# A change to a kernel

A Trainium2 kernel in raw Bass. Each change is traced through the code before it is run; then its result is given, and at the end why.

## The inputs

From the reference program:

~~~python
D_MODEL = 2048
BATCH = 1
SEQ = 512
DEPTH = 1
DEC_BATCH = 8
DEC_SEQ = 8
PAST_LEN = 4096
PAGE_SIZE = 128
CONV_DIM = D_MODEL
CONV_WIDTH = 3
GLA_HEADS = 4
GLA_DK_TOT = D_MODEL // 2
GLA_DV_TOT = D_MODEL
GLA_DK = GLA_DK_TOT // GLA_HEADS
GLA_DV = GLA_DV_TOT // GLA_HEADS
GLA_RANK = 16
GLA_TAU = 16.0
GLA_CHUNK = 64
NORM_EPS = 1e-6
SPLITS = (D_MODEL, D_MODEL, CONV_DIM, CONV_DIM, CONV_DIM, CONV_DIM,
          GLA_DK_TOT, GLA_DK_TOT, GLA_DV_TOT, GLA_DV_TOT, GLA_RANK)
IN_WIDTH = 2 * D_MODEL + 4 * CONV_DIM + 2 * GLA_DK_TOT + 2 * GLA_DV_TOT + GLA_RANK
kernel_name = "hybrid_shortconv_gla_step"
_drawn_inputs = setup_inputs
def setup_inputs(seed: int = 0) -> dict:
    key = jax.random.key(seed)
    ks = jax.random.split(key, 16)
    f32 = jnp.float32
    x_prompt = jax.random.normal(ks[0], (BATCH, SEQ, D_MODEL), f32)
    x_sample = jax.random.normal(ks[1], (DEC_BATCH, DEC_SEQ, D_MODEL), f32)
    state_conv = jax.random.normal(ks[2], (DEPTH, DEC_BATCH, CONV_WIDTH - 1, CONV_DIM), f32)
    state_gla = 0.5 * jax.random.normal(ks[3], (DEPTH, DEC_BATCH, GLA_HEADS, GLA_DK, GLA_DV), f32)
    norm_g = 1.0 + 0.02 * jax.random.normal(ks[4], (DEPTH, D_MODEL), f32)
    w_in = jax.random.normal(ks[5], (DEPTH, D_MODEL, IN_WIDTH), f32) * D_MODEL ** -0.5
    conv_w = jax.random.normal(ks[6], (DEPTH, CONV_WIDTH, CONV_DIM), f32) * CONV_WIDTH ** -0.5
    w_alpha2 = jax.random.normal(ks[7], (DEPTH, GLA_RANK, GLA_DK_TOT), f32) * GLA_RANK ** -0.5
    b_alpha = 0.01 * jax.random.normal(ks[8], (DEPTH, GLA_DK_TOT), f32)
    gla_norm_g = 1.0 + 0.02 * jax.random.normal(ks[9], (DEPTH, GLA_DV), f32)
    w_branch_a = jax.random.normal(ks[10], (DEPTH, CONV_DIM, D_MODEL), f32) * CONV_DIM ** -0.5
    w_branch_b = jax.random.normal(ks[11], (DEPTH, GLA_DV_TOT, D_MODEL), f32) * GLA_DV_TOT ** -0.5
    w_out = jax.random.normal(ks[12], (DEPTH, D_MODEL, D_MODEL), f32) * D_MODEL ** -0.5
    final_norm_g = 1.0 + 0.02 * jax.random.normal(ks[13], (D_MODEL,), f32)
    return {"x_prompt": x_prompt, "x_sample": x_sample, "state_conv": state_conv,
            "state_gla": state_gla, "norm_g": norm_g, "w_in": w_in, "conv_w": conv_w,
            "w_alpha2": w_alpha2, "b_alpha": b_alpha, "gla_norm_g": gla_norm_g,
            "w_branch_a": w_branch_a, "w_branch_b": w_branch_b, "w_out": w_out,
            "final_norm_g": final_norm_g}
def setup_inputs(seed=0):
    import zlib
    import numpy as np
    out = dict(_drawn_inputs(seed))
    spreads = {}
    factors = {'b_alpha': 8.0, 'gla_norm_g': 8.0, 'final_norm_g': 2.773}
    for name, (base, spread) in spreads.items():
        noise = np.random.default_rng([zlib.crc32(name.encode()), seed]).standard_normal(out[name].shape)
        drawn = base * np.exp(spread * noise) if base else spread * noise
        out[name] = __import__('jax').numpy.asarray(drawn.astype(out[name].dtype))
    for name, factor in factors.items():
        out[name] = (out[name] * factor).astype(out[name].dtype)
    return out
~~~

## The kernel

This version passes the check below. Parts that the changes do not touch are left out, as marked.

~~~python
from contextlib import ExitStack
import concourse.bass as bass
from concourse import mybir
ALU = mybir.AluOpType
ACT = mybir.ActivationFunctionType
AX_X = mybir.AxisListType.X
F32 = mybir.dt.float32
F32R = mybir.dt.float32r
U8 = mybir.dt.uint8
P = 128
EPS = 1e-6
TAU = 16.0
LEVELS = [64, 32, 16, 8, 4, 2, 1]
NLEVEL = len(LEVELS) + 1
STEPS = (["q"] * 2 + ["k"] * 2 + ["v"] * 4 + ["conv_c", "conv_x", "conv_b", "conv_g"] * 4
         + ["gla_gate"] * 4 + ["gate_a"] * 4 + ["gate_b"] * 4)
NSTEP = len(STEPS)
LAST_READER = {"q": "act", "k": "act", "v": "act", "conv_c": "act", "gate_a": "act", "gate_b": "act",
               "conv_x": "dve", "conv_b": "dve", "conv_g": "dve", "gla_gate": "dve"}
def hybrid_kernel(nc, x_prompt, x_sample, state_conv, state_gla, norm_g, w_in, conv_w, w_alpha2,
                  b_alpha, gla_norm_g, w_branch_a, w_branch_b, w_out, final_norm_g,
                  const_f32,
                  y_prompt, y_sample, new_conv_prompt, new_gla_prompt, new_conv_sample, new_gla_sample):
    D = x_prompt.shape[2]
    TP = x_prompt.shape[1]
    NS, LS = x_sample.shape[0], x_sample.shape[1]
    TS = NS * LS
    T = TP + TS
    H, DK, DV = state_gla.shape[2:]
    RANK = w_alpha2.shape[1]
    KT = D // P
    NT = TP // P
    KK, VV = DK // P, DV // P
    CH = KT // H
    UNIT = KT * P
    XA_STEP = 3
    SCALED_BY_DVE, SCALED_BY_ACT = (0, 1, 2), (3, 4)
    HALF = T // 2
    LAST = T - P
    S0 = P - TS
    NB = NT + NS
    assert (KT, NT, KK, VV, CH, TS, RANK) == (16, 4, 2, 4, 4, 64, 16)
# ... lines 43 to 54 left out
    za_d = nc.dram_tensor("za_d", [KT, P, 2, T], F32R, kind="Internal").ap()
    zb_d = nc.dram_tensor("zb_d", [KT, P, 2, T], F32R, kind="Internal").ap()
    gate_d = nc.dram_tensor("gate_d", [2, KT, P, T], F32, kind="Internal").ap()
    ma_d = nc.dram_tensor("ma_d", [KT, P, T], F32, kind="Internal").ap()
    ctx = ExitStack()
    with ctx:
# ... lines 61 to 63 left out
        ctx.enter_context(nc.sbuf_tensor("arena", [P, arena_bytes // 4], F32))
        size = {F32: 4, F32R: 4, U8: 1}
        cursor = {"at": base}
        def put(name, shape, dt):
            t = nc.alloc_sbuf_tensor_at(name, shape, dt, offset=cursor["at"])
            n = size[dt]
            for s in shape[1:]:
                n *= s
            cursor["at"] += (n + 31) // 32 * 32
            return t
        raw = [put(f"raw{n}", [P, UNIT], F32) for n in range(2)]
        w_hi = [put(f"w_hi{n}", [P, UNIT], F32R) for n in range(2)]
        w_lo = [put(f"w_lo{n}", [P, UNIT], F32R) for n in range(2)]
        ident = put("ident", [P, P], F32)
# ... lines 78 to 85 left out
        act_y = put("act_y", [P, KT, 2, T], F32R)
# ... lines 87 to 96 left out
        vec_rows = put("vec_rows", [P, P], F32)
# ... lines 98 to 111 left out
        s_prompt = put("s_prompt", [P, KK, DV], F32)
        z_tile = put("z_tile", [P, 2, T], F32R)
        u_tile = put("u_tile", [P, TP + 2 + NS * (LS + 2)], F32)
        ssq = put("ssq", [P, P], F32)
        rstd = put("rstd", [P, P], F32)
        decay_end = put("decay_end", [P, KK, NB], F32)
        w2h = put("w2h", [RANK, DK], F32)
        conv_tail = put("conv_tail", [P, CH, 2 * NS + 2], F32)
        cursor["at"] = max(cursor["at"], staging_end)
        lr_t = put("lr_t", [P, T], F32)
        cvec = put("cvec", [P, 64], F32)
        conv_state = put("conv_state", [P, KT, 2 * NS], F32)
        masks = put("masks", [P, NLEVEL, P], U8)
# ... lines 125 to 128 left out
        acc = [ctx.enter_context(nc.psum_tensor(f"acc{n}", [P, 1024], F32)) for n in range(2)]
        bank = ctx.enter_context(nc.psum_tensor("bank", [P, 4, 512], F32))
        A0 = 512 - HALF
        cbal, cconv, cgla = 0, 8, 8 + 3 * KT
        NVEC = cgla + VV
        G4 = 4
        NXT = (NT + 1) * (KT // G4)
        S = {}
        def sem(name):
            S[name] = ctx.enter_context(nc.semaphore(name))
            return S[name]
        const_in, ident_in, g_in = sem("const_in"), sem("ident_in"), sem("g_in")
        x_in = [sem(f"x_in{n}") for n in range(NT + 1)]
        raw_in = [sem(f"raw_in{n}") for n in range(2)]
        lr_zero = sem("lr_zero")
        hi_ready, lo_ready, unit_done = sem("hi_ready"), sem("lo_ready"), sem("unit_done")
        act_freed, dve_freed = sem("act_freed"), sem("dve_freed")
        act_self, dve_self, passed = sem("act_self"), sem("dve_self"), sem("passed")
        sq_done, eps_set, rms_in, x_scaled, vec_t, vec_ready, cst_t, cst_ready = (
            sem(n) for n in ("sq_done", "eps_set", "rms_in", "x_scaled", "vec_t", "vec_ready", "cst_t", "cst_ready"))
        xt_done, h_hi, h_lo = sem("xt_done"), sem("h_hi"), sem("h_lo")
        w2_in, logits, abs_done, neg_part, soft_part, cum_ready = (
            sem(n) for n in ("w2_in", "logits", "abs_done", "neg_part", "soft_part", "cum_ready"))
        eb_ready, qe_ready, kd_diff, kd_exp, kd_ready, kd_turned, kd_saved = (
            sem(n) for n in ("eb_ready", "qe_ready", "kd_diff", "kd_exp", "kd_ready", "kd_turned", "kd_saved"))
        lvl_diff, lvl_exp, lvl_ready, gram_done, lvl_merged = (
            sem(n) for n in ("lvl_diff", "lvl_exp", "lvl_ready", "gram_done", "lvl_merged"))
        v_turned, v_saved = sem("v_turned"), sem("v_saved")
# ... lines 157 to 176 left out
        START = 1
        block = ctx.enter_context(nc.Block())
        U_BODY = 1
        U_A = U_BODY + H * NSTEP
        U_B = U_A + KT
        U_O = U_B + KT
        U_END = U_O + KT
        act_upto = [sum(LAST_READER.get(k) == "act" for k in STEPS[:s + 1]) for s in range(NSTEP)]
        dve_upto = [sum(LAST_READER.get(k) == "dve" for k in STEPS[:s + 1]) for s in range(NSTEP)]
        ACT_PER, DVE_PER = act_upto[-1], dve_upto[-1]
        ACT0 = 1
        def wait_turn(eng, s, value):
            eng.wait_ge(s, value)
            eng.sem_inc(passed, 1)
        def load_unit(sp, u, src, par):
            if not isinstance(u, int) or u >= 2:
                wait_turn(sp, lo_ready, u - 1 + START)
            k, c = src.shape[1], src.shape[2]
            sp.dma_start(raw[par][:, :].rearrange("p (k c) -> p k c", k=k), src).then_inc(raw_in[par], 16)
        def round_hi(act, u, par, turns):
            act.wait_ge(raw_in[par], 16 * turns)
            if not isinstance(u, int) or u >= 2:
                act.wait_ge(unit_done, u - 1 + START)
            nc.scalar.activation(w_hi[par][:, :], raw[par][:, :], ACT.Copy).then_inc(hi_ready, 1)
        def subtract_lo(dve, u, par):
            dve.wait_ge(hi_ready, u + 1)
            nc.vector.tensor_tensor(w_lo[par][:, :], raw[par][:, :], w_hi[par][:, :].bitcast(F32),
                                    ALU.subtract).then_inc(lo_ready, 1)
        PASSES = ((0, 0), (0, 1), (1, 0))
        def channel_unit(pe, u, par, x, last_tile=None):
            pe.wait_ge(lo_ready, u + 1 + START)
            out = acc[par]
            for k in range(KT):
                if last_tile and k == KT - 1:
                    pe.wait_ge(*last_tile)
                for n, (a, b) in enumerate(PASSES):
                    w = (w_hi, w_lo)[a][par][:, k * P:(k + 1) * P]
                    for j in range(2):
                        mm = nc.tensor.matmul(out[:, A0 + j * HALF:A0 + (j + 1) * HALF], w,
                                              x[:, k, b, j * HALF:(j + 1) * HALF],
                                              start=(k == 0 and n == 0), stop=(k == KT - 1 and n == 2))
            mm.then_inc(unit_done, 1)
        def par_of(s):
            return (U_BODY + s) % 2
        def turns_of(i, u_lit, per):
            return (per // 2) * i + (u_lit // 2 + 1)
        @block.sync
        def _(sp):
            sp.dma_start(ident[:, :], const_f32[:, 0:P]).then_inc(ident_in, 16)
            sp.dma_start(x_rows[:, 0, :], x_prompt[0, 0:P, :]).then_inc(x_in[0], 16)
            sp.dma_start(g_rows[:, :], norm_g[0].partition_broadcast(P)).then_inc(g_in, 16)
            for t in range(1, NT):
                sp.dma_start(x_rows[:, t, :], x_prompt[0, t * P:(t + 1) * P, :]).then_inc(x_in[t], 16)
            sp.dma_start(x_rows[0:TS, NT, :], xs_rows).then_inc(x_in[NT], 16)
            sp.wait_ge(lr_zero, 1)
            sp.dma_start(raw[0][:, :].rearrange("p (k c) -> p k c", k=KT)[:, :, 0:RANK],
                         w_in_k[:, :, c_lr:c_lr + RANK]).then_inc(raw_in[0], 16)
            def step_src(i, s):
                kind = STEPS[s]
                n = s - STEPS.index(kind)
                if kind in ("q", "k"):
                    c = (c_q if kind == "q" else c_k) + n * P + i * DK
                    return w_in_k[:, :, bass.ds(c, P)]
                if kind == "v":
                    return w_in_k[:, :, bass.ds(i * DV + (c_v + n * P), P)]
                if kind.startswith("conv"):
                    n //= 4
                c0 = {"conv_c": c_cc, "conv_x": c_cx, "conv_b": c_cb, "conv_g": c_cg,
                      "gla_gate": c_gg, "gate_a": c_ga, "gate_b": c_gb}[kind]
                return w_in_k[:, :, bass.ds(i * (CH * P) + (c0 + n * P), P)]
            with sp.Fori(0, H) as i:
                for s in range(NSTEP):
                    load_unit(sp, i * NSTEP + (U_BODY + s), step_src(i, s), par_of(s))
            for u0, w in ((U_A, w_a_k), (U_B, w_b_k), (U_O, w_o_k)):
                with sp.Fori(0, KT // 2) as i:
                    for n in range(2):
                        load_unit(sp, i * 2 + (u0 + n), w[:, :, bass.ds(i * (2 * P) + n * P, P)], (u0 + n) % 2)
            for t in SCALED_BY_DVE:
                sp.wait_ge(y_dve, SCALED_BY_DVE.index(t) + 1)
                sp.dma_start(y_prompt[0, t * P:(t + 1) * P, :], resid[:, t, :]).then_inc(y_out_sp, 16)
            sp.wait_ge(y_out_sp, 16 * len(SCALED_BY_DVE))
        @block.gpsimd
        def _(pool):
            nc.gpsimd.memset(raw[0][:, :], 0.0).then_inc(lr_zero, 1)
            pool.dma_start(vec_rows[cbal:cbal + 8, :], b_alpha[0].rearrange("(k p) -> k p", p=P)).then_inc(const_in, 16)
            pool.dma_start(vec_rows[cconv:cconv + 3 * KT, :],
                           conv_w[0].rearrange("j (k p) -> (j k) p", p=P)).then_inc(const_in, 16)
# ... lines 264 to 266 left out
            pool.dma_start(reset[:, :], const_f32[:, P:P + T]).then_inc(const_in, 16)
            pool.dma_start(seq_sel[:, :], const_f32[:, P + T:P + T + NS]).then_inc(const_in, 16)
            mask_stage = mix_tile[:, :, :].rearrange("p a t -> p (a t)")[:, 0:NLEVEL * P]
            pool.dma_start(mask_stage, const_f32[:, P + T + NS:P + T + NS + NLEVEL * P]).then_inc(const_in, 16)
            pool.wait_ge(const_in, 16 * 7)
            pool.wait_ge(xt_done, NXT)
            pool.wait_ge(vec_ready, 1)
            pool.wait_ge(cst_ready, 1)
            def head(i, last):
                pool.dma_start(w2h[:, :], w_alpha2[0, :, bass.ds(i * DK, DK)]).then_inc(w2_in, 16)
                def load_state(j):
                    if j >= 2:
                        wait_turn(pool, st_out[j % 2], i * (8 * NS) + 16 * (j // 2))
                    pool.dma_start(states[:, j % 2, :, :],
                                   state_gla[0, j, bass.ds(i, 1), :, :].rearrange("h (k p) v -> p (h k) v", p=P)
                                   ).then_inc(st_in[j % 2], 16)
                def wait_z(m):
                    step = STEPS.index("conv_g") + 4 * m if m < 4 else STEPS.index("gla_gate") + m - 4
                    wait_turn(pool, dve_freed, i * DVE_PER + dve_upto[step] + START)
                load_state(0)
                load_state(1)
                for j in range(NS):
                    wait_turn(pool, seq_upd, i * NS + (j + 1))
                    pool.dma_start(new_gla_sample[0, j, bass.ds(i, 1), :, :].rearrange("h (k p) v -> p (h k) v", p=P),
                                   states[:, j % 2, :, :]).then_inc(st_out[j % 2], 16)
                    if j + 2 < NS:
                        load_state(j + 2)
                    if j in (2, 6):
                        n = j // 4
                        wait_z(n)
                        pool.dma_start(za_d[bass.ds(i * CH + n, 1)].rearrange("k p h t -> p (k h) t"),
                                       z_tile[:, :, :]).then_inc(z_out, 16)
                for n in (2, 3):
                    wait_z(n)
                    pool.dma_start(za_d[bass.ds(i * CH + n, 1)].rearrange("k p h t -> p (k h) t"),
                                   z_tile[:, :, :]).then_inc(z_out, 16)
                    if n == 2:
                        wait_turn(pool, chunk_state, i * NT + NT)
                        pool.dma_start(new_gla_prompt[0, 0, bass.ds(i, 1), :, :].rearrange("h (k p) v -> p (h k) v", p=P),
                                       s_prompt[:, :, :]).then_inc(sp_out, 16)
                for n in range(4):
                    wait_z(4 + n)
                    pool.dma_start(zb_d[bass.ds(i * CH + n, 1)].rearrange("k p h t -> p (k h) t"),
                                   z_tile[:, :, :]).then_inc(z_out, 16)
                    if n == 0:
                        wait_turn(pool, tail_saved, i + 1)
                        pool.dma_start(new_conv_prompt[0, 0, :, bass.ds(i * (CH * P), CH * P)],
                                       mix_tile[0:2, 0, 0:CH * P]).then_inc(tail_out, 16)
                        pool.dma_start(new_conv_sample[0, :, :, bass.ds(i * (CH * P), CH * P)].rearrange("s r d -> (s r) d"),
                                       mix_tile[2:2 + 2 * NS, 0, 0:CH * P]).then_inc(tail_out, 16)
                for n in range(8):
                    wait_turn(pool, act_freed, i * ACT_PER + (ACT0 + act_upto[STEPS.index("gate_a") + n]) + START)
                    pool.dma_start(gate_d[n // 4, bass.ds(i * CH + n % 4, 1)].rearrange("k p t -> p (k t)"),
                                   gate_tile[:, n % 2, :]).then_inc(gate_out[n % 2], 16)
                    if n == 0:
                        wait_turn(pool, z_out, i * 128 + 128)
                        wait_turn(pool, sp_out, i * 16 + 16)
                        wait_turn(pool, tail_out, i * 32 + 32)
                        wait_turn(pool, st_out[0], i * (8 * NS) + 8 * NS)
                        wait_turn(pool, st_out[1], i * (8 * NS) + 8 * NS)
                    if last and XA_STEP * n < KT:
                        k0, k1 = XA_STEP * n, min(XA_STEP * (n + 1), KT)
                        pool.dma_start(act_x[:, k0:k1, :, :].rearrange("p k h t -> p k (h t)"),
                                       za_d[k0:k1].rearrange("k p h t -> p k (h t)")).then_inc(xa_in, 16)
                wait_turn(pool, gate_out[0], i * 64 + 64)
                wait_turn(pool, gate_out[1], i * 64 + 64)
# ... lines 333 to 353 left out
            def next_b(i, n):
                wait_turn(pool, mix_lo, i * 2 + (n + 1))
                pool.dma_start(mix_tile[:, n, :], ma_d[bass.ds(i * 2 + (n + 2), 1)].rearrange("k p t -> p (k t)")
                               ).then_inc(ma_in[n], 16)
                pool.dma_start(gate_tile[:, n, :], gate_d[1, bass.ds(i * 2 + (n + 2), 1)].rearrange("k p t -> p (k t)")
                               ).then_inc(gate_in[n], 16)
# ... lines 360 to 363 left out
            for t in range(NT):
                pool.dma_start(resid[:, t, :], x_prompt[0, t * P:(t + 1) * P, :]).then_inc(resid_in, 16)
            pool.dma_start(resid[0:S0, NT, :], x_prompt[0, LAST:TP, :]).then_inc(resid_in, 16)
            pool.dma_start(resid[S0:P, NT, :], xs_rows).then_inc(resid_in, 16)
            pool.dma_start(gfin[:, :], final_norm_g.partition_broadcast(P)).then_inc(resid_in, 16)
# ... lines 369 to 375 left out
        def queries(tokens, l):
            if l == len(LEVELS):
                return tokens
            B = LEVELS[l]
            return tokens.rearrange("p (c n) -> p c n", n=2 * B)[:, :, B:2 * B]
        def prompt_blocks(t, n):
            return t[:, :, 0:TP].rearrange("p k (c n) -> p k c n", n=n)
        def sample_blocks(t, n):
            return t[:, :, TP:T].rearrange("p k (c n) -> p k c n", n=n)
        @block.scalar
        def _(act):
            A = nc.scalar.activation
            act.sem_inc(act_freed, START)
            def row_root(t):
                n = P if t < NT else TS
                act.wait_ge(x_in[t], 16)
                if t:
                    act.wait_ge(sq_done, t)
                A(w_lo[1][0:n, :], x_rows[0:n, t, :], ACT.Square,
                  accum_out=stat[0:n, t:t + 1]).then_inc(sq_done, 1)
                act.wait_ge(sq_done, t + 1)
                A(stat[0:n, 16 + t:17 + t], stat[0:n, t:t + 1], ACT.Sqrt, bias=eps[0:n, :], scale=1.0 / D
                  ).then_inc(rms_in, 1)
            act.wait_ge(eps_set, 1)
            row_root(0)
            row_root(1)
            round_hi(act, 0, 0, 1)
            for t in range(NT + 1):
                if t + 2 <= NT:
                    row_root(t + 2)
                n = P if t < NT else TS
                for g in range(KT // G4):
                    act.wait_ge(xt_done, t * (KT // G4) + g + 1)
                    A(act_y[:, g * G4:(g + 1) * G4, 0, t * P:t * P + n],
                      acc[g // 2][:, g % 2 * 512:g % 2 * 512 + G4 * n].rearrange("p (k t) -> p k t", k=G4),
                      ACT.Copy).then_inc(h_hi, 1)
            round_hi(act, 1, 1, 1)
            act.wait_ge(unit_done, 1 + START)
            A(lr_t[:, 0:TP], bank[:, 2, :], ACT.Copy)
            A(lr_t[:, TP:T], bank[:, 3, 0:TS], ACT.Copy).then_inc(act_freed, 1)
            with act.Fori(0, H) as i:
                for s, kind in enumerate(STEPS):
                    n = s - STEPS.index(kind)
                    u1 = i * NSTEP + (U_BODY + s + 1)
                    round_hi(act, u1, par_of(s + 1), turns_of(i, U_BODY + s + 1, NSTEP))
                    par = par_of(s)
                    out = acc[par][:, A0:A0 + T]
                    act.wait_ge(unit_done, i * NSTEP + (U_BODY + s + 1) + START)
                    if kind == "q":
                        A(qk[:, 0, n, :], out, ACT.Copy, scale=DK ** -0.5).then_inc(act_freed, 1)
                    if kind == "k":
                        A(qk[:, 1, n, :], out, ACT.Copy).then_inc(act_freed, 1)
                    if kind == "v":
                        if n < 2:
                            act.wait_ge(dve_freed, i * DVE_PER + START)
                        else:
                            act.wait_ge(v_turned, i * VV + (n - 1))
                        A(mix_tile[:, n % 2, :], out, ACT.Copy).then_inc(act_freed, 1)
                    if kind in ("conv_c", "conv_g", "gla_gate"):
                        act.wait_ge(dve_freed, i * DVE_PER + dve_upto[s - 1] + START)
                    if s == 8:
                        act.wait_ge(v_turned, i * VV + (VV - 1))
                    if kind == "conv_c":
                        A(mix_tile[:, 0, :], out, ACT.Copy).then_inc(act_freed, 1)
                    if kind == "conv_g":
                        A(mix_tile[:, 0, :], out, ACT.Sigmoid).then_inc(cg_sig, 1)
                    if kind == "gla_gate":
                        A(mix_tile[:, 1, :], out, ACT.Sigmoid).then_inc(cg_sig, 1)
                    if kind in ("conv_g", "gla_gate"):
                        m = n // 4 if kind == "conv_g" else 4 + n
                        act.wait_ge(z_f32, i * 8 + (m + 1))
                        if m:
                            act.wait_ge(z_out, i * 128 + 16 * m)
                        A(z_tile[:, 0, :], mix_tile[:, 1, :], ACT.Copy).then_inc(z_hi, 1)
                    if kind in ("gate_a", "gate_b"):
                        m = n if kind == "gate_a" else 4 + n
                        if m >= 2:
                            act.wait_ge(gate_out[m % 2], i * 64 + 16 * (m // 2))
                        else:
                            act.wait_ge(w2_in, i * 16 + 16)
                        A(gate_tile[:, m % 2, :], out, ACT.Sigmoid).then_inc(act_freed, 1)
                    if s == 1:
                        act.wait_ge(logits, i + 1)
                        for kk in range(KK):
                            ap = bank[:, 2 * kk:2 * kk + 2, :].rearrange("p b c -> p (b c)")[:, A0:A0 + T]
                            ins = A(dec[:, kk, :], ap, ACT.Abs, bias=cvec[:, bass.ds(i * KK + (cbal + kk), 1)])
# ... lines 462 to 474 left out
                    if s == 4:
                        act.wait_ge(kd_turned, i + 1)
                        A(kd_rows[:, 0:NT, :], bank[:, 0:2, :], ACT.Copy)
                        A(kd_rows[S0:P, NT, :], bank[S0:P, 2, 0:DK], ACT.Copy).then_inc(kd_saved, 1)
                    if s == 8:
                        act.wait_ge(v_saved, i * VV + VV)
                        A(v2[S0:P, 0, :], v_rows[S0:P, NT, :], ACT.Copy)
                        A(v2[0:TS, 0, :], v_rows[S0:P, NT, :], ACT.Copy).then_inc(v2_hi, 1)
                    if 8 <= s < 8 + len(LEVELS):
                        l = s - 8
                        act.wait_ge(lvl_diff, i * len(LEVELS) + (l + 1))
                        for half, sign in ((0, -1), (1, 1)):
                            B = LEVELS[l]
# ... lines 488 to 492 left out
                    if s == 16:
                        act.wait_ge(seq_mm, i * NS + NS)
                        act.wait_ge(lvl_merged, i * NLEVEL + NLEVEL)
                        A(o_t[:, :, TP:T], bank[:, 2, 0:VV * TS].rearrange("p (v t) -> p v t", v=VV),
                          ACT.Copy).then_inc(inter_saved, 1)
                    if 17 <= s < 17 + NT:
                        c = s - 17
# ... lines 500 to 503 left out
                        A(dec[:, 0, 0:512].rearrange("p (v t) -> p v t", v=VV), ap, ACT.Square)
                        A(o_t[:, :, c * P:(c + 1) * P], ap, ACT.Copy).then_inc(chunk_sq, 1)
                    if 18 <= s <= 18 + NT:
                        c = s - 18
# ... lines 508 to 512 left out
                    if s == 24:
                        act.wait_ge(tail_turned, i + 1)
                        A(mix_tile[0:2 * NS + 2, 0, 0:CH * P], bank[0:2 * NS + 2, 0, :], ACT.Copy).then_inc(tail_saved, 1)
            with act.Fori(0, KT // 2) as i:
                for n in range(2):
                    u1 = U_A + n + 1
                    round_hi(act, i * 2 + u1, u1 % 2, turns_of(i, u1, 2))
            with act.Fori(0, KT // 2) as i:
                for n in range(2):
# ... lines 522 to 524 left out
                    A(act_x[:, bass.ds(i * 2 + n, 1), 0, :].rearrange("p k t -> p (k t)"), gate_tile[:, n, :],
                      ACT.Copy).then_inc(mix_hi, 1)
            def squares(m):
                act.wait_ge(out_sum, m + 1 + START)
                if not isinstance(m, int) or m >= 1:
                    act.wait_ge(squared, m)
                for t in range(NT + 1):
                    ins = A(mix_tile[:, :, :].rearrange("p a t -> p (a t)")[:, t * P:(t + 1) * P],
                            resid[:, t, bass.ds(m * P, P)], ACT.Square,
                            accum_out=parts[:, bass.ds(m * (NT + 1) + t, 1)])
                ins.then_inc(squared, 1)
            def out_tiles(i, first, last):
                for n in range(2):
                    u1 = U_O + n + 1
                    if not (last and n == 1):
                        round_hi(act, i * 2 + u1, u1 % 2, turns_of(i, u1, 2))
                    act.wait_ge(unit_done, i * 2 + u1 + START)
                    if not first:
                        act.wait_ge(out_turned, i * 2 + (n - 1))
                    A(gate_tile[:, n, :], acc[(U_O + n) % 2][:, A0:A0 + T], ACT.Copy).then_inc(act_freed, 1)
                    if not (first and n == 0):
                        squares(i * 2 + (n - 1))
# ... lines 547 to 555 left out
            for t in SCALED_BY_ACT:
                A(resid[:, t, :], resid[:, t, :], ACT.Copy, scale=stat[:, 24 + t:25 + t]).then_inc(y_act, 1)
        @block.tensor
        def _(pe):
            pe.sem_inc(unit_done, START)
            pe.wait_ge(ident_in, 16)
            def forget_code(t):
                n = P if t < NT else TS
                for k in range(KT):
                    for m, (a, b) in enumerate(PASSES):
                        mm = nc.tensor.matmul(bank[:, 2 + t // NT, t % NT * P:t % NT * P + n],
                                              (w_hi, w_lo)[a][0][:, k * P:(k + 1) * P],
                                              act_y[:, k, b, t * P:t * P + n],
                                              start=(k == 0 and m == 0), stop=(k == KT - 1 and m == 2))
                return mm
            for t in range(NT + 1):
                n = P if t < NT else TS
                pe.wait_ge(x_scaled, t + 1)
                for g in range(KT // G4):
                    if t:
# ... lines 576 to 581 left out
                    tr.then_inc(xt_done, 1)
                if t == 1:
                    pe.wait_ge(lo_ready, 1 + START)
                if t:
                    forget_code(t - 1)
            pe.wait_ge(const_in, 16 * 7)
            nc.tensor.transpose(bank[:, 0, 0:NVEC], vec_rows[0:NVEC, :], ident[0:NVEC, 0:NVEC]).then_inc(vec_t, 1)
            for k in range(KT):
                tr = nc.tensor.transpose(bank[:, 1, k * 2 * NS:(k + 1) * 2 * NS], conv_rows[:, k * P:(k + 1) * P],
                                         ident[0:2 * NS, 0:2 * NS])
            tr.then_inc(cst_t, 1)
            pe.wait_ge(h_lo, NXT)
            forget_code(NT).then_inc(unit_done, 1)
            with pe.Fori(0, H) as i:
                for s, kind in enumerate(STEPS):
# ... lines 597 to 602 left out
                    if LAST_READER[STEPS[k2]] == "act":
                        pe.wait_ge(act_freed, i * ACT_PER + (ACT0 + act_upto[k2] - back * ACT_PER) + START)
                    else:
                        pe.wait_ge(dve_freed, i * DVE_PER + (dve_upto[k2] - back * DVE_PER) + START)
                    channel_unit(pe, u, par, act_y)
                    if s == 1:
                        pe.wait_ge(w2_in, i * 16 + 16)
                        for kk in range(KK):
                            ap = bank[:, 2 * kk:2 * kk + 2, :].rearrange("p b c -> p (b c)")
                            for j in range(2):
                                mm = nc.tensor.matmul(ap[:, A0 + j * HALF:A0 + (j + 1) * HALF],
                                                      w2h[:, kk * P:(kk + 1) * P],
                                                      lr_t[0:RANK, j * HALF:(j + 1) * HALF], start=True, stop=True)
                        mm.then_inc(logits, 1)
                    if 5 <= s <= 8:
                        m = s - 5
                        pe.wait_ge(act_freed, i * ACT_PER + (ACT0 + act_upto[s - 1]) + START)
                        if m == 0:
                            pe.wait_ge(kd_saved, i + 1)
# ... lines 622 to 637 left out
                    if 9 <= s <= 16:
# ... lines 639 to 654 left out
                        for kk in range(KK):
                            for n2 in range(2):
                                mm = nc.tensor.matmul(bank[:, kk, :], kd_seq[:, j % 2, kk * P:(kk + 1) * P],
                                                      v2[:, n2, :], start=(n2 == 0), stop=(n2 == 1))
                        mm.then_inc(seq_mm, 1)
                        if l < len(LEVELS):
                            pe.wait_ge(lvl_ready, i * len(LEVELS) + (l + 1))
# ... lines 662 to 733 left out
            def turn_out(m, n, unordered):
                pe.wait_ge(act_freed, m + (ACT0 + H * ACT_PER + 1) + START)
                if unordered:
                    pe.wait_ge(out_sum, m - 1 + START)
                for c in range(NT + 1):
                    t0 = c * P if c < NT else LAST
                    b, o = 2 * n + c // 4, c % 4 * P
                    tr = nc.tensor.transpose(bank[:, b, o:o + P], gate_tile[:, n, t0:t0 + P], ident[:, :])
                tr.then_inc(out_turned, 1)
            def out_tiles(i, first):
                for n in range(2):
                    u = i * 2 + (U_O + n)
                    if first:
                        pe.wait_ge(dve_freed, H * DVE_PER + 2 * KT - 1 + n + START)
                        channel_unit(pe, u, (U_O + n) % 2, act_x, (mix_lo, KT))
                    else:
                        pe.wait_ge(act_freed, i * 2 + (ACT0 + H * ACT_PER + n - 1) + START)
                        channel_unit(pe, u, (U_O + n) % 2, act_x)
                    if not (first and n == 0):
                        turn_out(i * 2 + (n - 1), 1 - n, not first)
# ... lines 754 to 758 left out
        def _(dve):
            V = nc.vector
            for sm in (lo_ready, dve_freed, out_sum):
                dve.sem_inc(sm, START)
            V.memset(eps[:, :], EPS).then_inc(eps_set, 1)
            count = [0]
            base = [0]
            def link(ins):
                count[0] += 1
                ins.then_inc(dve_self, 1)
                dve.wait_ge(dve_self, base[0] + count[0])
            def refined(root, ms, eps_ap, one, two):
                link(V.reciprocal(one, root))
                if eps_ap is None:
                    link(V.tensor_tensor(two, ms, one, ALU.mult))
                else:
                    link(V.scalar_tensor_tensor(out=two, in0=ms, scalar=eps_ap, in1=one, op0=ALU.add, op1=ALU.mult))
                link(V.tensor_tensor(two, two, one, ALU.mult))
                link(V.tensor_scalar(two, two, -0.5, 1.5, ALU.mult, ALU.add))
                link(V.tensor_tensor(one, one, two, ALU.mult))
            V.memset(mean_w[:, :], 1.0 / DV)
            def scale_rows(t):
                n = P if t < NT else TS
                dve.wait_ge(rms_in, t + 1)
                link(V.tensor_scalar(stat[0:n, 8 + t:9 + t], stat[0:n, t:t + 1], 1.0 / D, EPS, ALU.mult, ALU.add))
                refined(stat[0:n, 16 + t:17 + t], stat[0:n, 8 + t:9 + t], None, stat[0:n, 24 + t:25 + t],
                        stat[0:n, 32 + t:33 + t])
                if t == 0:
                    dve.wait_ge(g_in, 16)
                V.scalar_tensor_tensor(out=x_rows[0:n, t, :], in0=x_rows[0:n, t, :], scalar=stat[0:n, 24 + t:25 + t],
                                       in1=g_rows[0:n, :], op0=ALU.mult, op1=ALU.mult).then_inc(x_scaled, 1)
            scale_rows(0)
            for t in range(NT + 1):
                if t < NT:
                    scale_rows(t + 1)
                if t == 0:
                    subtract_lo(dve, 0, 0)
                n = P if t < NT else TS
                for g in range(KT // G4):
                    dve.wait_ge(h_hi, t * (KT // G4) + g + 1)
                    hk = act_y[:, g * G4:(g + 1) * G4, :, t * P:t * P + n]
                    V.tensor_tensor(hk[:, :, 1, :],
                                    acc[g // 2][:, g % 2 * 512:g % 2 * 512 + G4 * n].rearrange("p (k t) -> p k t", k=G4),
                                    hk[:, :, 0, :].bitcast(F32), ALU.subtract).then_inc(h_lo, 1)
            dve.wait_ge(const_in, 16 * 7)
            V.tensor_copy(masks[:, :, :].rearrange("p l t -> p (l t)"),
                          mix_tile[:, :, :].rearrange("p a t -> p (a t)")[:, 0:NLEVEL * P])
            dve.wait_ge(vec_t, 1)
            V.tensor_copy(cvec[:, 0:NVEC], bank[:, 0, 0:NVEC]).then_inc(vec_ready, 1)
            dve.wait_ge(cst_t, 1)
            V.tensor_copy(conv_state[:, :, :].rearrange("p k r -> p (k r)"), bank[:, 1, 0:KT * 2 * NS]
                          ).then_inc(cst_ready, 1)
            SELF0 = count[0]
            subtract_lo(dve, 1, 1)
            SELF_PER = 56
            with dve.Fori(0, H) as i:
                count[0] = 0
                base[0] = i * SELF_PER + SELF0
                def level_diff(l):
                    B = LEVELS[l]
                    ins = None
                    for view, ok in ((prompt_blocks, True), (sample_blocks, 2 * B <= LS)):
                        if ok:
                            c = view(cum, 2 * B)
                            for kk in range(KK):
                                ref = c[:, kk, :, B - 1:B].to_broadcast(list(c[:, kk].shape))
                                ins = V.tensor_tensor(view(dec, 2 * B)[:, kk], c[:, kk], ref, ALU.subtract)
                    ins.then_inc(lvl_diff, 1)
                def level_mult(l):
                    B = LEVELS[l]
                    tt = T if 2 * B <= LS else TP
                    dve.wait_ge(lvl_exp, i * len(LEVELS) + (l + 1))
                    for half, src in ((0, 1), (1, 0)):
                        for kk in range(KK):
                            a = dec[:, kk, 0:tt].rearrange("p (c n) -> p c n", n=2 * B)[:, :, half * B:(half + 1) * B]
                            b = qk[:, src, kk, 0:tt].rearrange("p (c n) -> p c n", n=2 * B)[:, :, half * B:(half + 1) * B]
                            ins = V.tensor_tensor(a, a, b, ALU.mult)
                    ins.then_inc(lvl_ready, 1)
                for s, kind in enumerate(STEPS):
# ... lines 838 to 848 left out
                    if kind == "conv_x":
# ... lines 850 to 853 left out
                        V.tensor_copy(us[:, :, 0:2], conv_state[:, bass.ds(i * CH + c, 1), :]
                                      .rearrange("p k (s r) -> p (k s) r", r=2))
                        dve.wait_ge(act_freed, i * ACT_PER + (ACT0 + act_upto[s - 1]) + START)
                        dve.wait_ge(unit_done, i * NSTEP + (U_BODY + s + 1) + START)
                        V.tensor_tensor(u_tile[:, 2:TP + 2], mix_tile[:, 0, 0:TP], out[:, 0:TP], ALU.mult)
# ... lines 859 to 1038 left out
            def add_turned(m, n):
                dve.wait_ge(out_turned, m + 1)
                two = bank[:, 2 * n:2 * n + 2, :].rearrange("p b c -> p (b c)")
                dst = resid[:, :, bass.ds(m * P, P)]
                V.tensor_tensor(dst, dst, two[:, 0:(NT + 1) * P].rearrange("p (t c) -> p t c", c=P), ALU.add
                                ).then_inc(out_sum, 1)
            def weight(m):
                dve.wait_ge(squared, m + 1)
                dst = resid[:, :, bass.ds(m * P, P)]
                g = gfin[:, bass.ds(m * P, P)].rearrange("p (o c) -> p o c", o=1).to_broadcast([P, NT + 1, P])
                V.tensor_tensor(dst, dst, g, ALU.mult).then_inc(weighted, 1)
            def out_tiles(i, first, last):
                for n in range(2):
                    u1 = U_O + n + 1
                    if not (last and n == 1):
                        subtract_lo(dve, i * 2 + u1, u1 % 2)
                    if first and n == 1:
                        dve.wait_ge(resid_in, 16 * (NT + 3))
                    if not (first and n == 0):
                        add_turned(i * 2 + (n - 1), 1 - n)
                    if not first:
                        weight(i * 2 + (n - 2))
# ... lines 1061 to 1080 left out
_INS = ["x_prompt", "x_sample", "state_conv", "state_gla", "norm_g", "w_in", "conv_w", "w_alpha2", "b_alpha",
# ... lines 1082 to 1096 left out
def kernel(**inputs):
# ... lines 1098 to 1103 left out
    for name in _INS:
        a = _np.ascontiguousarray(inputs[name])
        arrays[f"in_{name}"] = a
        args.append(nc.dram_tensor(f"in_{name}", a.shape, _mybir.dt.from_np(a.dtype), kind="ExternalInput").ap())
# ... lines 1108 to 1111 left out
    args.append(nc.dram_tensor("in_const_f32", a.shape, _mybir.dt.float32, kind="ExternalInput").ap())
# ... lines 1113 to 1115 left out
    for n, shape in enumerate(outs):
        args.append(nc.dram_tensor(f"out_{n}", shape, _mybir.dt.float32, kind="ExternalOutput").ap())
# ... lines 1118 to 1121 left out
~~~

## The check

Each version is built for the chip and then run in the instruction-level simulator with its race detector on. The run must end, and the outputs must be finite and agree with the reference within bounds. A version can fail by a data race, a semaphore race, a deadlock, NaN or inf, wrong values, a read of memory that it has not written, or a refusal by the build. The simulator fills memory that was never written with NaN and refuses most reads of bytes that still belong to an earlier tile.

## Change 1, to the kernel above

~~~diff
--- before.py
+++ after.py
@@ -33,6 +33,7 @@
     KK, VV = DK // P, DV // P
     CH = KT // H
     UNIT = KT * P
+    LR_LO = 32
     XA_STEP = 3
     SCALED_BY_DVE, SCALED_BY_ACT = (0, 1, 2), (3, 4)
     HALF = T // 2
@@ -115,7 +116,7 @@
         ssq = put("ssq", [P, P], F32)
         rstd = put("rstd", [P, P], F32)
         decay_end = put("decay_end", [P, KK, NB], F32)
-        w2h = put("w2h", [RANK, DK], F32)
+        w2h = put("w2h", [LR_LO + RANK, DK], F32)
         conv_tail = put("conv_tail", [P, CH, 2 * NS + 2], F32)
         cursor["at"] = max(cursor["at"], staging_end)
         lr_t = put("lr_t", [P, T], F32)
@@ -144,9 +145,10 @@
         hi_ready, lo_ready, unit_done = sem("hi_ready"), sem("lo_ready"), sem("unit_done")
         act_freed, dve_freed = sem("act_freed"), sem("dve_freed")
         act_self, dve_self, passed = sem("act_self"), sem("dve_self"), sem("passed")
-        sq_done, eps_set, rms_in, x_scaled, vec_t, vec_ready, cst_t, cst_ready = (
-            sem(n) for n in ("sq_done", "eps_set", "rms_in", "x_scaled", "vec_t", "vec_ready", "cst_t", "cst_ready"))
+        sq_done, eps_set, rms_in, x_scaled, cst_t, cst_ready = (
+            sem(n) for n in ("sq_done", "eps_set", "rms_in", "x_scaled", "cst_t", "cst_ready"))
         xt_done, h_hi, h_lo = sem("xt_done"), sem("h_hi"), sem("h_lo")
+        lr_sum, w2_zero = sem("lr_sum"), sem("w2_zero")
         w2_in, logits, abs_done, neg_part, soft_part, cum_ready = (
             sem(n) for n in ("w2_in", "logits", "abs_done", "neg_part", "soft_part", "cum_ready"))
         eb_ready, qe_ready, kd_diff, kd_exp, kd_ready, kd_turned, kd_saved = (
@@ -270,10 +272,12 @@
             pool.dma_start(mask_stage, const_f32[:, P + T + NS:P + T + NS + NLEVEL * P]).then_inc(const_in, 16)
             pool.wait_ge(const_in, 16 * 7)
             pool.wait_ge(xt_done, NXT)
-            pool.wait_ge(vec_ready, 1)
             pool.wait_ge(cst_ready, 1)
+            nc.gpsimd.memset(w2h[:, :], 0.0).then_inc(w2_zero, 1)
+            pool.wait_ge(w2_zero, 1)
             def head(i, last):
-                pool.dma_start(w2h[:, :], w_alpha2[0, :, bass.ds(i * DK, DK)]).then_inc(w2_in, 16)
+                for r0 in (0, LR_LO):
+                    pool.dma_start(w2h[r0:r0 + RANK, :], w_alpha2[0, :, bass.ds(i * DK, DK)]).then_inc(w2_in, 16)
                 def load_state(j):
                     if j >= 2:
                         wait_turn(pool, st_out[j % 2], i * (8 * NS) + 16 * (j // 2))
@@ -382,6 +386,9 @@
             return t[:, :, 0:TP].rearrange("p k (c n) -> p k c n", n=n)
         def sample_blocks(t, n):
             return t[:, :, TP:T].rearrange("p k (c n) -> p k c n", n=n)
+        def lr_parts(h):
+            prompt = bank[:, 2:4, :].rearrange("p b (q h t) -> p (b q) h t", q=2, h=2)
+            return prompt[:, :, h, :], bank[:, 0, h * TS:(h + 1) * TS]
         @block.scalar
         def _(act):
             A = nc.scalar.activation
@@ -399,10 +406,11 @@
             act.wait_ge(eps_set, 1)
             row_root(0)
             row_root(1)
-            round_hi(act, 0, 0, 1)
             for t in range(NT + 1):
                 if t + 2 <= NT:
                     row_root(t + 2)
+                if t == 1:
+                    round_hi(act, 0, 0, 1)
                 n = P if t < NT else TS
                 for g in range(KT // G4):
                     act.wait_ge(xt_done, t * (KT // G4) + g + 1)
@@ -411,8 +419,8 @@
                       ACT.Copy).then_inc(h_hi, 1)
             round_hi(act, 1, 1, 1)
             act.wait_ge(unit_done, 1 + START)
-            A(lr_t[:, 0:TP], bank[:, 2, :], ACT.Copy)
-            A(lr_t[:, TP:T], bank[:, 3, 0:TS], ACT.Copy).then_inc(act_freed, 1)
+            A(lr_t[:, 0:TP].rearrange("p (c t) -> p c t", c=NT), lr_parts(0)[0], ACT.Copy)
+            A(lr_t[:, TP:T], lr_parts(0)[1], ACT.Copy).then_inc(act_freed, 1)
             with act.Fori(0, H) as i:
                 for s, kind in enumerate(STEPS):
                     n = s - STEPS.index(kind)
@@ -452,7 +460,7 @@
                         if m >= 2:
                             act.wait_ge(gate_out[m % 2], i * 64 + 16 * (m // 2))
                         else:
-                            act.wait_ge(w2_in, i * 16 + 16)
+                            act.wait_ge(w2_in, i * 32 + 32)
                         A(gate_tile[:, m % 2, :], out, ACT.Sigmoid).then_inc(act_freed, 1)
                     if s == 1:
                         act.wait_ge(logits, i + 1)
@@ -561,12 +569,10 @@
             pe.wait_ge(ident_in, 16)
             def forget_code(t):
                 n = P if t < NT else TS
+                out = bank[:, 2 + t // 2, t % 2 * 256:t % 2 * 256 + 2 * n] if t < NT else bank[:, 0, 0:2 * n]
                 for k in range(KT):
-                    for m, (a, b) in enumerate(PASSES):
-                        mm = nc.tensor.matmul(bank[:, 2 + t // NT, t % NT * P:t % NT * P + n],
-                                              (w_hi, w_lo)[a][0][:, k * P:(k + 1) * P],
-                                              act_y[:, k, b, t * P:t * P + n],
-                                              start=(k == 0 and m == 0), stop=(k == KT - 1 and m == 2))
+                    mm = nc.tensor.matmul(out, w_hi[0][:, k * P:(k + 1) * P],
+                                          act_y[:, k, :, t * P:t * P + n], start=(k == 0), stop=(k == KT - 1))
                 return mm
             for t in range(NT + 1):
                 n = P if t < NT else TS
@@ -585,7 +591,7 @@
                 if t:
                     forget_code(t - 1)
             pe.wait_ge(const_in, 16 * 7)
-            nc.tensor.transpose(bank[:, 0, 0:NVEC], vec_rows[0:NVEC, :], ident[0:NVEC, 0:NVEC]).then_inc(vec_t, 1)
+            nc.tensor.transpose(bank[:, 1, 256:256 + NVEC], vec_rows[0:NVEC, :], ident[0:NVEC, 0:NVEC])
             for k in range(KT):
                 tr = nc.tensor.transpose(bank[:, 1, k * 2 * NS:(k + 1) * 2 * NS], conv_rows[:, k * P:(k + 1) * P],
                                          ident[0:2 * NS, 0:2 * NS])
@@ -606,13 +612,14 @@
                         pe.wait_ge(dve_freed, i * DVE_PER + (dve_upto[k2] - back * DVE_PER) + START)
                     channel_unit(pe, u, par, act_y)
                     if s == 1:
-                        pe.wait_ge(w2_in, i * 16 + 16)
+                        pe.wait_ge(w2_in, i * 32 + 32)
+                        pe.wait_ge(lr_sum, 1)
                         for kk in range(KK):
                             ap = bank[:, 2 * kk:2 * kk + 2, :].rearrange("p b c -> p (b c)")
                             for j in range(2):
                                 mm = nc.tensor.matmul(ap[:, A0 + j * HALF:A0 + (j + 1) * HALF],
                                                       w2h[:, kk * P:(kk + 1) * P],
-                                                      lr_t[0:RANK, j * HALF:(j + 1) * HALF], start=True, stop=True)
+                                                      lr_t[0:LR_LO + RANK, j * HALF:(j + 1) * HALF], start=True, stop=True)
                         mm.then_inc(logits, 1)
                     if 5 <= s <= 8:
                         m = s - 5
@@ -791,8 +798,6 @@
             for t in range(NT + 1):
                 if t < NT:
                     scale_rows(t + 1)
-                if t == 0:
-                    subtract_lo(dve, 0, 0)
                 n = P if t < NT else TS
                 for g in range(KT // G4):
                     dve.wait_ge(h_hi, t * (KT // G4) + g + 1)
@@ -800,16 +805,25 @@
                     V.tensor_tensor(hk[:, :, 1, :],
                                     acc[g // 2][:, g % 2 * 512:g % 2 * 512 + G4 * n].rearrange("p (k t) -> p k t", k=G4),
                                     hk[:, :, 0, :].bitcast(F32), ALU.subtract).then_inc(h_lo, 1)
+                if t == 0:
+                    dve.wait_ge(hi_ready, 1)
+                    lr_w = w_hi[0][:, :].rearrange("p (k c) -> p k c", k=KT)
+                    V.tensor_tensor(lr_w[:, :, LR_LO:LR_LO + RANK],
+                                    raw[0][:, :].rearrange("p (k c) -> p k c", k=KT)[:, :, 0:RANK],
+                                    lr_w[:, :, 0:RANK].bitcast(F32), ALU.subtract).then_inc(lo_ready, 1)
+            subtract_lo(dve, 1, 1)
             dve.wait_ge(const_in, 16 * 7)
             V.tensor_copy(masks[:, :, :].rearrange("p l t -> p (l t)"),
                           mix_tile[:, :, :].rearrange("p a t -> p (a t)")[:, 0:NLEVEL * P])
-            dve.wait_ge(vec_t, 1)
-            V.tensor_copy(cvec[:, 0:NVEC], bank[:, 0, 0:NVEC]).then_inc(vec_ready, 1)
             dve.wait_ge(cst_t, 1)
+            V.tensor_copy(cvec[:, 0:NVEC], bank[:, 1, 256:256 + NVEC])
             V.tensor_copy(conv_state[:, :, :].rearrange("p k r -> p (k r)"), bank[:, 1, 0:KT * 2 * NS]
                           ).then_inc(cst_ready, 1)
             SELF0 = count[0]
-            subtract_lo(dve, 1, 1)
+            dve.wait_ge(act_freed, ACT0 + START)
+            lr_p, lr_s = lr_t[:, 0:TP].rearrange("p (c t) -> p c t", c=NT), lr_t[:, TP:T]
+            V.tensor_tensor(lr_p, lr_p, lr_parts(1)[0], ALU.add)
+            V.tensor_tensor(lr_s, lr_s, lr_parts(1)[1], ALU.add).then_inc(lr_sum, 1)
             SELF_PER = 56
             with dve.Fori(0, H) as i:
                 count[0] = 0
~~~

### Trace

1. Hunks in order.
- `LR_LO = 32` added.
- `w2h` grows from [16, 256] to [48, 256].
- `vec_t`, `vec_ready` removed; `lr_sum`, `w2_zero` added.
- Pool: drops the `vec_ready` wait, memsets `w2h`, two `w2h` DMAs per head on `w2_in`.
- `lr_parts(h)`: views of banks 2, 3 and bank 0.
- Act: `round_hi(act, 0, 0, 1)` moves into the t loop at t == 1; `lr_t` copies read `lr_parts(0)`; `w2_in` wait becomes `i * 32 + 32`.
- PE: `forget_code` issues one matmul per k; the vec transpose moves to `bank[:, 1, 256:316]`; logits wait on `w2_in`, `lr_sum` and contract over 48 rows.
- DVE: unit 0's low part goes into `w_hi[0]` columns 32:48 after the t == 0 loop; `subtract_lo(dve, 1, 1)` moves up; `cvec` reads bank 1; two adds into `lr_t` raise `lr_sum`.

2. Space. `put` counts `shape[1:]`, so `w2h` keeps 1024 bytes per partition and no address moves. `_constants`, `kernel` and PE lines 576 to 581 are left out.

3. Prologue waits: is there a cycle? NXT = 20. Act copies t=0 need `xt_done` 1..4, met after `scale_rows(0)`. At t=1 Act runs `row_root(3)`, then `round_hi` unit 0, which waits only on `raw_in[0] >= 16` (SP, after `lr_zero`), giving `hi_ready` = 1. DVE at t=0 runs `scale_rows(1)`, `h_hi` 1..4, then waits `hi_ready >= 1`, which Act reaches with no further DVE work. DVE raises `lo_ready` to 2. PE at t == 1 waits `lo_ready >= 2` after its t=1 transposes, which needed `x_scaled` 2, already given. The chain closes.

4. Moved `subtract_lo(dve, 1, 1)`. It waits `hi_ready >= 2`: Act's `round_hi(act, 1, 1, 1)` follows copies needing `xt_done` 20 and `raw_in[1]`, whose load has `u` = `i * NSTEP + 1` and waits `lo_ready >= 1`. PE's transposes, `cst_t` and `forget_code(NT)` need `const_in` and `h_lo` 20, both independent of this wait. `w_lo[1]` is the dump of `row_root`; its last Square is followed by `act.wait_ge(sq_done, 5)` before `hi_ready` 2. Ordered.

5. New write to `w_hi[0]`. Act wrote the whole tile from `raw[0]`, zero outside columns 0:16 of each k block. DVE writes columns 32:48 after `hi_ready >= 1`; PE reads after `lo_ready >= 2`. Unit 2's load into `raw[0]` waits `lo_ready >= 2`; its `round_hi` waits `unit_done >= 2`, raised by `forget_code(NT)`. Both reuses are ordered.

6. `forget_code` layout. t=0: bank 2, 0:256; t=1: bank 2, 256:512; t=2, 3: bank 3 likewise; t=4: bank 0, 0:128. The moving operand is [128, 2, n], 2n columns, matching `out`. Each group ends before the next `start`; the Trainium skill's page PSUM — Partial Sum Buffer states that a first matmul clears bits, not data, so t=0's sums survive t=1's start. `lr_parts` maps (b q) to tile 2b+q, h at offset 128h; the sample part has h at 64h. The indices agree.

7. Values. Partitions 0:16 hold hi·(x_hi + x_lo) after the add, partitions 32:48 lo·(x_hi + x_lo), the rest zero. `w2h` holds the same weights on rows 0:16 and 32:48 and zeros on 16:32, so the 48-row contraction gives the full product. All 128 partitions of `lr_t` are written.

8. `w2h` and `w2_in`. The memset follows `xt_done >= 20` and `cst_ready >= 1`, as the first DMA did; the DMAs follow `w2_zero`. Head 0 waits 32, head 3 waits 128. Head i+1's DMAs follow the `gate_out` waits of head i, behind Act's `w2_in` wait, itself after PE's logits. Only full totals are waited for.

9. Removed `vec_t` and `vec_ready`. The vec transpose (NVEC = 60, columns 256:316) precedes the conv transposes (0:256), and matmuls complete in program order, so `cst_t` covers both. DVE reads `cvec`'s source after `cst_t`; `cst_ready` rides the following DVE instruction. Act's reading of `cvec` follows `logits`, behind `lr_sum`, later in the DVE queue. Bank 0 now has `forget_code(4)` as its only prologue writer.

10. The `lr_t` adds against Act. `dve.wait_ge(act_freed, 2)` follows both Act copies, so Act's and DVE's reads of banks 2, 3, 0 do not overlap. PE's logits overwrite banks 0 to 3 only after `lr_sum >= 1`. The two adds touch disjoint columns.

11. New PSUM concurrency: DVE reading bank 1 against other engines. PE wrote bank 1 before `cst_t` and next writes bank 0. In the loop PE s=0 and s=1 write `acc`, separate tensors. The logits write bank 1 after `lr_sum`, raised after DVE's bank 1 copies in its queue. Before `logits`, Act reads banks 2, 3, 0 only of `bank`. No shared bank.

12. Does the moved `round_hi` meet a neighbour hazard on Act? It writes `w_hi[0]`, between `row_root(3)` and copies into `act_y`; no shared bytes. PE's guards on `acc` reuse (lines 576 to 581) are left out. `forget_code(t - 1)` reads `act_y` low halves of tile t-1, under the same position as before, and `forget_code(4)` follows `h_lo >= 20`.

13. DVE neighbours. After the move, the `masks` copy reads the staging in `mix_tile` following `subtract_lo(dve, 1, 1)`. Who writes `mix_tile` next? Act at s=4 (`v`, n=0), after `unit_done` for that step, which PE raises after s=1's `lr_sum` wait; `lr_sum` comes later than the `masks` copy on DVE. Pool's head DMAs into tiles that may share the staging region (`conv_rows`, `vec_rows`, `x_rows`, `g_rows`) follow `xt_done` 20 and `cst_ready`, which covers PE's reads of `vec_rows` through `cst_t`. No `link` was added, so `SELF0` and `SELF_PER = 56` hold.

14. `lo_ready` counts: start 1, unit 0 gives 2, unit 1 gives 3, loop units continue in order; `channel_unit` for u=1 waits 3. `hi_ready` 1 then 2. `act_freed` is unchanged in count.

15. Operand legality. DVE writes an F32R view and reads an F32 bitcast, 4-byte aligned, both SBUF inputs at partition 0. The adds take one PSUM input each. The pool memset is on SBUF. The matmul outputs stay within one bank at 256 columns; the logits operands both start at partition 0 with K = 48. DMA to partitions 32:48 is a dim-0 slice.

16. Weighing. No fault certain on every schedule was found, nor a possible one in the printed lines. The riskiest new access is PE's logits overwriting banks 0, 2, 3 while DVE adds from them and reading `lr_t`; `pe.wait_ge(lr_sum, 1)` closes it. Next is the `w_hi[0]` write, closed by `hi_ready` and `lo_ready`. The forecast is a pass.

Verdict before the run: it passes the check (chance of passing: 77 in 100).

### Result

The version passed the check.

## Why change 1 passed

A near version failed with a data race:

~~~text
PsumBankConflict: PSUM bank conflict (core 0): DVE READ(bank) and the earlier PE WRITE(bank) both use PSUM bank 5, partitions 0-31, and nothing orders them: the earlier instruction is PE instruction #161 and engine DVE is only synchronized with PE instructions through #145.
Prior Instruction I-2208 :  PE Matmult out=[dt.float32@bank_set+752:[[2048, 128], [1, 16]]] in=[dt.float32@ident_55_set:[[128, 16], [1, 16]], dt.float32@conv_rows_69_set+1920:[[2048, 16], [1, 128]]] start_tensor_calc=True stop_tensor_calc=True is_transpose=True tile_size=(32, 128) tile_position=(0, 0)  update:S[cst_t]++1
[cut]
~~~

From that version to this one:

~~~diff
--- before.py
+++ after.py
@@ -146,6 +146,6 @@
         act_freed, dve_freed = sem("act_freed"), sem("dve_freed")
         act_self, dve_self, passed = sem("act_self"), sem("dve_self"), sem("passed")
-        sq_done, eps_set, rms_in, x_scaled, vec_t, vec_ready, cst_t, cst_ready = (
-            sem(n) for n in ("sq_done", "eps_set", "rms_in", "x_scaled", "vec_t", "vec_ready", "cst_t", "cst_ready"))
+        sq_done, eps_set, rms_in, x_scaled, cst_t, cst_ready = (
+            sem(n) for n in ("sq_done", "eps_set", "rms_in", "x_scaled", "cst_t", "cst_ready"))
         xt_done, h_hi, h_lo = sem("xt_done"), sem("h_hi"), sem("h_lo")
         lr_sum, w2_zero = sem("lr_sum"), sem("w2_zero")
@@ -273,5 +273,4 @@
             pool.wait_ge(const_in, 16 * 7)
             pool.wait_ge(xt_done, NXT)
-            pool.wait_ge(vec_ready, 1)
             pool.wait_ge(cst_ready, 1)
             nc.gpsimd.memset(w2h[:, :], 0.0).then_inc(w2_zero, 1)
@@ -593,5 +592,5 @@
                     forget_code(t - 1)
             pe.wait_ge(const_in, 16 * 7)
-            nc.tensor.transpose(bank[:, 1, 256:256 + NVEC], vec_rows[0:NVEC, :], ident[0:NVEC, 0:NVEC]).then_inc(vec_t, 1)
+            nc.tensor.transpose(bank[:, 1, 256:256 + NVEC], vec_rows[0:NVEC, :], ident[0:NVEC, 0:NVEC])
             for k in range(KT):
                 tr = nc.tensor.transpose(bank[:, 1, k * 2 * NS:(k + 1) * 2 * NS], conv_rows[:, k * P:(k + 1) * P],
@@ -817,7 +816,6 @@
             V.tensor_copy(masks[:, :, :].rearrange("p l t -> p (l t)"),
                           mix_tile[:, :, :].rearrange("p a t -> p (a t)")[:, 0:NLEVEL * P])
-            dve.wait_ge(vec_t, 1)
-            V.tensor_copy(cvec[:, 0:NVEC], bank[:, 1, 256:256 + NVEC]).then_inc(vec_ready, 1)
             dve.wait_ge(cst_t, 1)
+            V.tensor_copy(cvec[:, 0:NVEC], bank[:, 1, 256:256 + NVEC])
             V.tensor_copy(conv_state[:, :, :].rearrange("p k r -> p (k r)"), bank[:, 1, 0:KT * 2 * NS]
                           ).then_inc(cst_ready, 1)
~~~

The place most open to breaking is PSUM `bank[:, 1]`. The change moves the vec transpose from `bank[:, 0, 0:NVEC]` to `bank[:, 1, 256:256 + NVEC]`, columns 256:316. The 16 `conv_rows` transposes write columns 0:256 of that same bank right after it. In the earlier kernel the two sat in different banks, so reading `cvec` after `vec_t` was safe.

The deciding rule comes from the Trainium skill's page PSUM — Partial Sum Buffer: two engines must be kept apart per bank and 32-partition quadrant, even on disjoint columns. The message enforces the same rule.

The near version ran `dve.wait_ge(vec_t, 1)` and then copied `cvec`. The message shows DVE synchronized through PE #145 and the conflicting write at #161, 16 instructions later. I-2208 writes `bank_set+752` (512 + 15 × 16), reads `conv_rows` at 1920 (15 × 128) and updates `cst_t`, so it is the k = 15 transpose. The DVE read is cut from the message, but in the near version the `cvec` copy is the only DVE read of `bank` that comes before `dve.wait_ge(cst_t, 1)`, so it is that copy.

Here that copy follows `dve.wait_ge(cst_t, 1)`, raised by the last transpose. TensorE completes matmuls in program order (skill page TensorE: Matmul & The Clock Gate), so the wait covers all 17 writes. PE's next printed write to this bank is the logits, behind `pe.wait_ge(lr_sum, 1)`. A chip run: not run.

The trace in hindsight. The forecast was right. Steps 9 and 11 decided it: the `cvec` copy follows `cst_t`, which covers every prologue write to bank 1, and the logits wait on `lr_sum`. Step 16 ranked the `lr_sum` wait as the riskiest place; the near version's failure points to the bank 1 read instead. Steps 3 and 12 rested on left-out PE guards for the `act_y` and `acc` hand-offs. Step 8 rested on the left-out calls of `head`. Step 13 guessed at which tiles share staging and did not see left-out DVE writers of `mix_tile`. The pass settles these doubts for the simulator only.

To carry over. When a TensorE output is moved into a PSUM bank that other TensorE writes also fill, check that the reader on another engine waits for the last of those writes in that bank and quadrant that are not themselves held behind the reader (as the logits are by `lr_sum`), not only for the write of its own columns.
